# A change to a kernel

A Trainium2 kernel in Tile for eight cores. Each change is traced through the code before it is run; then its result is given, and at the end why.

## The inputs

From the reference program:

~~~python
D_MODEL = 1024
BATCH = 1
SEQ = 1024
DEPTH = 1
GRID_W = 64
CTX_LEN = 256
N_MOD = 6
EPS = 1e-6
NEG_INF = -1e30
HEAD_DIM = 64
NA_WIDTH = D_MODEL // 2
NA_HEADS = NA_WIDTH // HEAD_DIM
LRU_WIDTH = D_MODEL // 4
LRU_HEADS = 4
LRU_BLOCK = LRU_WIDTH // LRU_HEADS
SC_WIDTH = D_MODEL - NA_WIDTH - LRU_WIDTH
COL_Q = 0
COL_K = COL_Q + NA_WIDTH
COL_V = COL_K + NA_WIDTH
COL_RX = COL_V + NA_WIDTH
COL_RG = COL_RX + LRU_WIDTH
COL_SB = COL_RG + LRU_WIDTH
COL_SC = COL_SB + SC_WIDTH
COL_SX = COL_SC + SC_WIDTH
IN_WIDTH = COL_SX + SC_WIDTH
LRU_CONV = 4
LRU_CONV_LEFT = 2
RG_C = 8.0
SC_CONV = 3
SC_CONV_LEFT = 1
WIN_R = 8
WIN_C = 16
Q_COLS = 16
K_COLS = 32
N_EXPERTS = 16
N_GROUPS = 4
E_PER_GROUP = N_EXPERTS // N_GROUPS
TOP_K = 2
D_EXPERT = 512
kernel_name = 'hybrid_na_rglru_shortconv_moe_dit'
~~~

The reference program's inputs, by name, type and shape, before any split over the cores:

~~~text
x: bfloat16 [1, 1024, 1024]
c: bfloat16 [1, 1024]
ctx: bfloat16 [1, 256, 1024]
c_ctx: bfloat16 [1024]
w_ada: bfloat16 [1, 1024, 6144]
b_ada: bfloat16 [1, 6144]
norm_mix_g: bfloat16 [1, 1024]
w_in: bfloat16 [1, 1024, 2816]
lru_conv_w: bfloat16 [1, 4, 256]
lru_conv_b: bfloat16 [1, 256]
rg_w: bfloat16 [1, 2, 2, 4, 64, 64]
rg_b: bfloat16 [1, 2, 2, 256]
rg_lam: bfloat16 [1, 2, 256]
na_rpb: bfloat16 [1, 8, 15, 31]
sc_conv_w: bfloat16 [1, 3, 256]
sc_conv_b: bfloat16 [1, 256]
mix_out_g: bfloat16 [1, 1024]
w_out: bfloat16 [1, 1024, 1024]
norm_ffn_g: bfloat16 [1, 1024]
w_router: bfloat16 [1024, 16]
b_router: bfloat16 [16]
w_gate: bfloat16 [1, 16, 1024, 512]
w_up: bfloat16 [1, 16, 1024, 512]
w_down: bfloat16 [1, 16, 512, 1024]
final_g: bfloat16 [1024]
~~~

## The kernel

This version passes the check below. Parts that the changes do not touch are left out, as marked.

~~~python
import numpy as np
import ml_dtypes
import concourse.bass as bass
from concourse import mybir
A = mybir.AluOpType
F = mybir.ActivationFunctionType
X = mybir.AxisListType.X
bf = mybir.dt.bfloat16
f32 = mybir.dt.float32
f32r = mybir.dt.float32r
ALL = ("core_a", "core_b", "hbm")
G8 = [list(range(8))]
CAP = 48
NSL = CAP // 16
NEG = -1e30
DBG = False
def input_shard_spec():
    return {
        "x": (None, ALL, None),
        "ctx": (None, ALL, None),
        "c": (None, ALL),
        "c_ctx": (ALL,),
        "w_ada": (None, ALL, None),
        "w_in": (None, ALL, None),
        "lru_conv_w": (None, None, ("core_a", "core_b")),
        "lru_conv_b": (None, ("core_a", "core_b")),
        "rg_w": (None, None, None, ("core_a", "core_b"), None, "hbm"),
        "rg_b": (None, None, None, ALL),
        "rg_lam": (None, None, ALL),
        "na_rpb": (None, ALL, None, None),
        "sc_conv_w": (None, None, ALL),
        "sc_conv_b": (None, ALL),
        "w_gate": (None, ALL, None, None),
        "w_up": (None, ALL, None, None),
        "w_down": (None, ALL, None, None),
    }
KC0 = [0, 8, 24, 32]
COLCLS = [0, 1, 1, 2]
def _consts():
    b16 = lambda a: np.ascontiguousarray(a).astype(ml_dtypes.bfloat16)
    ident = np.eye(128)
    upper = np.triu(np.ones((128, 128)), 1)
    grp = np.zeros((128, 128))
# ... lines 44 to 46 left out
    iota = np.tile(np.arange(1, CAP + 1), (128, 1))
    addi = np.zeros((128, 128))
    for a in range(2):
        for b in range(2):
            addi[a * 64 : a * 64 + 64, b * 64 : b * 64 + 64] = np.eye(64)
    pack = b16(np.concatenate([ident, upper, grp, iota, addi], axis=1))
    sel = np.zeros((8, 128, 64))
    for c in range(8):
# ... lines 55 to 58 left out
    for rh in range(2):
        for cb in (0, 1, 3):
            m = np.full((8, 16, 12, 32), NEG)
            for r_ in range(8):
                row = rh * 8 + 7 - r_
                r0 = min(max(row - 4, 0), 8)
                for c_ in range(16):
                    col = cb * 16 + 15 - c_
                    c0 = min(max(col - 8, 0), 48)
                    for j in range(12):
                        kr = rh * 4 + j
# ... lines 70 to 72 left out
            masks[:, rh * 3 + COLCLS[cb], :] = m.reshape(128, 384)
    return pack, b16(sel), b16(masks)
def kernel(tc, ins, outs):
    nc = tc.nc
    V, S, P, T, Y = nc.vector, nc.scalar, nc.gpsimd, nc.tensor, nc.sync
# ... lines 78 to 82 left out
    def dbg(name, ap, shape, dt):
        if DBG:
            d = nc.dram_tensor(name, list(shape), dt)
            Y.dma_start(out=d[:], in_=ap)
    with tc.sbuf_pool(name="per", bufs=1) as per, tc.psum_pool(name="ps", bufs=2) as ps:
        def mm():
            return ps.tile([128, 512], f32, tag="mm", name="mm")
        def big():
            return ps.tile([128, 1024], f32, tag="s", name="s")
        def tt():
            return ps.tile([128, 1024], bf, tag="t", name="t")
        def tf():
            return ps.tile([128, 512], f32, tag="t", name="tf")
        x_sb = per.tile([128, 1024], bf, name="x_sb")
        idt = per.tile([128, 128], bf, name="idt")
        pack = per.tile([128, pack_np.shape[1] - 128], bf, name="pack")
        wo = per.tile([128, 8, 1024], bf, name="wo")
        wg = per.tile([128, 2, 8, 512], bf, name="wg")
        wu0 = per.tile([128, 8, 512], bf, name="wu0")
        g2b = per.tile([128, 1024], f32, name="g2b")
        af = per.tile([128, 8], f32, name="af")
        sf = per.tile([128, 8], f32, name="sf")
        g5b = per.tile([128, 1024], bf, name="g5b")
        vT = per.tile([128, 64], f32, name="vT")
        vT2 = per.tile([128, 16], f32, name="vT2")
        mhalf = per.tile([128, 1], f32, name="mhalf")
        wrA = per.tile([128, 8, 16], f32, name="wrA")
        cb16 = per.tile([128, 16], f32, name="cb16")
        yr = per.tile([128, 8, 128], f32, name="yr")
        ident = idt[:]
        upper = pack[:, 0:128]
        grp = pack[:, 128:256]
        iota = pack[:, 256 : 256 + CAP]
        addi = pack[:, 256 + CAP : 384 + CAP]
        V.memset(mhalf[:], -0.5)
        identf = per.tile([128, 128], f32, name="identf")
        with tc.sbuf_pool(name="ea", bufs=1) as ea:
            with tc.sbuf_pool(name="e0", bufs=1) as e0:
                ctx_sb = e0.tile([32, 1024], bf, name="ctx_sb")
                vr = e0.tile([64, 128], bf, name="vr")
                vr2 = e0.tile([16, 128], bf, name="vr2")
                wi_raw = e0.tile([128, 2816], bf, name="wi_raw")
                wa = e0.tile([128, 2048], bf, name="wa")
                wa2 = e0.tile([128, 4096], bf, name="wa2")
                sel = ea.tile([128, 64], bf, name="sel")
                V.memset(vr[:], 0.0)
                rs = ea.tile([128, 2], f32, name="rs")
                V.memset(rs[:], 0.0)
                vrb = ea.tile([16, 128], bf, name="vrb")
                V.memset(vr2[:], 0.0)
                rb = ea.tile([1, 832], bf, name="rb")
# ... lines 134 to 140 left out
                P.dma_start(out=vr[0:1, :], in_=ins["c"][:])
                P.dma_start(out=vr[1:2, :], in_=ins["c_ctx"][:].unsqueeze(0))
                P.dma_start(out=vr[56:64, :], in_=ins["norm_mix_g"][0].rearrange("(a b) -> a b", b=128))
                Y.dma_start(out=vr2[0:4, 0:64], in_=ins["lru_conv_w"][0])
# ... lines 145 to 151 left out
                rb_d = nc.dram_tensor("rb_d", [832], bf)
                Y.dma_start(out=rb_d[:].unsqueeze(0), in_=rb[:])
                tb = ea.tile([128, 6, 384], bf, name="tb")
                Y.dma_start(out=vrb[0:8, :], in_=ins["norm_ffn_g"][0].rearrange("(a b) -> a b", b=128))
# ... lines 156 to 159 left out
                rgw = ea.tile([128, 2, 2, 32], bf, name="rgw")
# ... lines 161 to 163 left out
                ms = ea.tile([128, 2], f32, name="ms")
                junk = e0.tile([128, 1024], bf, name="junk")
                V.tensor_copy(identf[:], ident)
                S.activation(junk[:], x_sb[:], F.Square, accum_out=ms[:, 0:1])
                S.activation(junk[0:32, :], ctx_sb[:], F.Square, accum_out=ms[0:32, 1:2])
                for (n, i) in ((128, 0), (32, 1)):
                    V.tensor_scalar(out=rs[0:n, i : i + 1], in0=ms[0:n, i : i + 1], scalar1=1 / 1024, scalar2=1e-6, op0=A.mult, op1=A.add)
                    P.tensor_tensor(out=rs[0:n, i : i + 1], in0=rs[0:n, i : i + 1], in1=mhalf[0:n, :], op=A.pow)
                pt = tt()
                pc = tt()
                for k in range(8):
                    T.transpose(pt[:, k * 128 : k * 128 + 128], x_sb[:, k * 128 : k * 128 + 128], ident)
                    T.transpose(pc[:, k * 32 : k * 32 + 32], ctx_sb[:, k * 128 : k * 128 + 128], ident[0:32, 0:32])
                xs, xT = [], []
                for h in range(2):
                    xs_ = e0.tile([128, 4, 160], bf, name=f"xs{h}")
# ... lines 180 to 182 left out
                    xT.append(ea.tile([128, 8, 640], bf, name=f"xr{h}"))
                def xk(k):
                    return xT[k // 4][:, :, (k % 4) * 160 : (k % 4) * 160 + 160]
                pv = tt()
                T.transpose(pv[:, 0:64], vr[:], ident[0:64, 0:64])
                V.tensor_copy(vT[:], pv[:, 0:64])
                th = ea.tile([128, 2], f32, name="th")
                condf = ea.tile([128, 2], f32, name="condf")
                cond = ea.tile([128, 2, 2], bf, name="cond")
# ... lines 192 to 199 left out
                msend = ea.tile([128, 32], f32, name="msend")
# ... lines 201 to 204 left out
                v2 = ea.tile([128, 16], f32, name="v2")
                V.tensor_copy(v2[:], pv[:, 0:16])
                V.tensor_copy(vT2[:], pv[:, 16:32])
                hb = ea.tile([64, 2], f32, name="hb")
                V.tensor_scalar(out=hb[:], in0=v2[0:64, 5:7], scalar1=0.5, scalar2=None, op0=A.mult)
                sp = ea.tile([64, 4], f32, name="sp")
# ... lines 211 to 216 left out
                sp4 = ea.tile([64, 1], f32, name="sp4")
                V.tensor_scalar(out=sp4[:], in0=sp[:, 3:4], scalar1=-4.0, scalar2=None, op0=A.mult)
                ws = e0.tile([128, 8, 384], bf, name="ws")
# ... lines 220 to 227 left out
                wr = e0.tile([128, 8, 384], bf, name="wr")
                mr = ea.tile([128, 8, 32], f32, name="mr")
                rsg = ea.tile([128, 8, 2], f32, name="rsg")
                with tc.collective(replica_groups=G8, shared_outs=[xT[0][:], xT[1][:], wr[:], mr[:], rsg[:]], sems=5) as cc:
                    AG = "R p f -> S p R f"
# ... lines 233 to 236 left out
                    i4 = cc.remote_dma_broadcast_einops(xT[1][:], xs[1][:].rearrange("p k t -> p (k t)"), remote_sem=cc.sems[4], repeat=AG)
                    cc.wait_inc(cc.sems[0], i0, acquire=[xT[0][:]])
                    cc.wait_inc(cc.sems[1], i1, acquire=[rsg[:]])
                    cc.wait_inc(cc.sems[2], i2, acquire=[mr[:]])
                    cc.wait_inc(cc.sems[3], i3, acquire=[wr[:]])
                    cc.wait_inc(cc.sems[4], i4, acquire=[xT[1][:]])
                rsr = ea.tile([128, 8, 160], f32, name="rsr")
                prs = [tf(), tf()]
# ... lines 245 to 249 left out
                m48 = ea.tile([128, 2, 48], f32, name="m48")
                mred = ea.tile([128, 32], f32, name="mred")
# ... lines 252 to 258 left out
                am = ea.tile([128, 2, 8], f32, name="am")
                shb = ea.tile([128, 2, 8, 2], bf, name="shb")
                V.scalar_tensor_tensor(out=am[:], in0=m48[:, :, 8:16], scalar=1.0, in1=vT[:, 56:64].unsqueeze(1).to_broadcast([128, 2, 8]), op0=A.add, op1=A.mult)
                V.tensor_copy(shb[:, :, :, 0], m48[:, :, 0:8])
                V.tensor_tensor(out=shb[:, :, :, 1], in0=m48[:, :, 0:8], in1=shb[:, :, :, 0], op=A.subtract)
                def gate(ap):
                    V.tensor_scalar(out=ap, in0=am[0 : ap.shape[0], 0, 0:1], scalar1=0.0, scalar2=None, op0=A.mult)
                mk = ea.tile([128, 6, 384], bf, name="mk")
# ... lines 267 to 283 left out
                wl = ea.tile([128, 2, 8, 384], bf, name="wl")
                wc = ea.tile([128, 2, 8, 256], bf, name="wc")
# ... lines 286 to 294 left out
            with tc.sbuf_pool(name="e1", bufs=1, reuse_waits="tile") as e1, tc.sbuf_pool(name="wk", bufs=2, reuse_waits="tile") as wk:
                Qhh = e1.tile([128, 8, 128], bf, name="Qhh")
                Qlo = e1.tile([128, 8, 128], bf, name="Qlo")
                Kst = e1.tile([128, 1280], bf, name="Kst")
                KW = e1.tile([128, 4, 16, 32], bf, name="KW")
                VW = e1.tile([64, 4, 16, 32], f32, name="VW")
                VTc = e1.tile([64, 256], f32, name="VTc")
                ones = e1.tile([128, 128], bf, name="ones")
                VO = e1.tile([128, 18, 128], f32, name="VO")
                P.memset(ones[:], 1.0)
                P.memset(VO[:, :, 64:128], 1.0)
                RXs = e1.tile([128, 1027], bf, name="RXs")
                RXc = e1.tile([128, 259], bf, name="RXc")
                gel = e1.tile([32, 1024], f32, name="gel")
                sb_ = e1.tile([32, 1024], f32, name="sb_")
                CX = e1.tile([32, 1026], f32, name="CX")
                ysend = e1.tile([128, 1024], f32, name="ysend")
                for t_, a, b in ((RXs, 0, 2), (RXs, 1026, 1027), (RXc, 0, 2), (RXc, 258, 259), (CX, 0, 1), (CX, 1025, 1026)):
                    P.memset(t_[:, a:b], 0.0)
                def proj(out, w, c0, c1, rhs):
                    for z in range(2):
                        for k in range(8):
                            T.matmul(out, lhsT=w[:, z, k, c0:c1], rhs=rhs(k), start=z == 0 and k == 0, stop=z == 1 and k == 7)
                def split(dst, src, bias):
                    S.activation(dst[64:128], src, F.Identity, bias=bias)
                    V.scalar_tensor_tensor(out=dst[0:64], in0=src, scalar=bias, in1=dst[64:128], op0=A.add, op1=A.subtract)
                def ksplit(t0, n, ut, bias):
                    S.activation(Kst[0:64, t0 : t0 + n], ut[0:64, 0:n], F.Identity, bias=bias)
                    V.scalar_tensor_tensor(out=Kst[64:128, t0 : t0 + n], in0=ut[0:64, 0:n], scalar=bias, in1=Kst[0:64, t0 : t0 + n], op0=A.add, op1=A.subtract)
                rsc = rsr[:, :, 128:160]
                def lat_mm(i, h):
                    pu = mm()
                    proj(pu[:], wl, i * 128, i * 128 + 128, lambda k: xk(k)[:, h * 4 : h * 4 + 4, 0:128])
                    return pu
                def lat(i, pus=None):
                    for h in range(2):
                        t0 = h * 512
                        pu = pus[h] if pus else lat_mm(i, h)
                        ut = wk.tile([128, 512], f32, name="ut")
# ... lines 334 to 373 left out
                msend2 = ea.tile([128, 32], f32, name="msend2")
                V.tensor_reduce(out=msend2[:], in_=pm[:, 0:64].rearrange("p (m a) -> p m a", a=2), axis=X, op=A.add)
                mr2 = ea.tile([128, 8, 32], f32, name="mr2")
                with tc.collective(replica_groups=G8, shared_outs=[mr2[:]], sems=1) as cc:
                    (recv,) = cc.sems
                    inc = cc.remote_dma_broadcast_einops(mr2[:], msend2[:], remote_sem=recv, repeat="R p f -> S p R f")
                    cc.wait_inc(recv, inc, acquire=[mr2[:]])
                bu = ea.tile([128, 5], f32, name="bu")
                bu2 = ea.tile([128, 5], f32, name="bu2")
# ... lines 383 to 388 left out
                ut = wk.tile([128, 512], f32, name="ut")
                V.tensor_tensor(out=ut[64:128, 0:256].rearrange("p (r t) -> p r t", t=32), in0=pu[64:128, 0:256].rearrange("p (r t) -> p r t", t=32), in1=rsc[64:128], op=A.mult)
                split(RXc[:, 2:258], ut[64:128, 0:256], bu[64:128, 4:5])
                diag = e1.tile([128, 4, 128], bf, name="diag")
                for k in range(4):
                    P.tensor_scalar(out=diag[:, k, :], in0=addi, scalar1=v2[:, k : k + 1], scalar2=None, op0=A.mult)
                rx = e1.tile([128, 1280], bf, name="rx")
# ... lines 396 to 401 left out
                bb = e1.tile([64, 1280], f32, name="bb")
                ti = e1.tile([64, 1280], f32, name="ti")
                tr = e1.tile([64, 1280], f32, name="tr")
                sq = e1.tile([64, 1280], f32, name="sq")
# ... lines 406 to 431 left out
                ut = wk.tile([128, 512], f32, name="ut")
# ... lines 433 to 448 left out
                def scores(i):
# ... lines 450 to 457 left out
                    nm = wk.tile([128, 1], f32, name="nm")
                    V.tensor_reduce(out=nm[:], in_=s[:, 256:896], axis=X, op=A.max, negate=True)
                    dg = wk.tile([128, 128], bf, name="dg")
                    V.tensor_scalar(out=dg[:], in0=ident, scalar1=nm[:], scalar2=None, op0=A.mult)
                    return dg
                def attend(i, dg, yp):
# ... lines 464 to 473 left out
                    pT = wk.tile([128, 640], f32, name="pT")
                    S.activation(pT[:], s[:, 0:640], F.Exp)
                    for b in range(5):
                        v_ = VO[:, cb * 4 + rh + b, :] if b < 3 else VO[:, 13 + b, :]
                        T.matmul(yp[:, cb * 128 : cb * 128 + 128], lhsT=v_, rhs=pT[:, b * 128 : b * 128 + 128], start=b == 0, stop=b == 4)
                dgs = [scores(0)]
                for i in range(8):
                    if i % 4 == 0:
                        yp = mm()
                    if i < 7:
                        dgs.append(scores(i + 1))
                    attend(i, dgs[i], yp)
                    rh, cb = i // 4, i % 4
                    y_ = yp[:, cb * 128 : cb * 128 + 128]
                    rc = wk.tile([64, 128], f32, name="rc")
# ... lines 489 to 501 left out
                sc = e1.tile([32, 1024], f32, name="sc")
# ... lines 503 to 506 left out
                dbg("d_ysend", ysend[:], [128, 1024], f32)
                with tc.collective(replica_groups=G8, shared_outs=[yr[:]], sems=1) as cc:
                    (recv,) = cc.sems
                    inc = cc.remote_dma_broadcast_einops(yr[:], ysend[:], remote_sem=recv, rearrange="R p (S f) -> S p R f")
                    cc.wait_inc(recv, inc, acquire=[yr[:]])
                mred2 = ea.tile([128, 32], f32, name="mred2")
                V.tensor_reduce(out=mred2[:], in_=mr2[:].rearrange("p r c -> p c r"), axis=X, op=A.add)
                V.tensor_tensor(out=m48[:, 0, 16:48], in0=mred2[:], in1=vT[:, 24:56], op=A.add)
                m48b = ea.tile([128, 8], bf, name="m48b")
                V.tensor_copy(m48b[:], m48[:, 0, 40:48])
                V.tensor_copy(sf[:], m48[:, 0, 24:32])
                for ci, dst in enumerate((g2b, g5b)):
                    pr = big()
                    for k in range(8):
                        if ci == 0:
                            T.matmul(pr[:, k * 128 : k * 128 + 128], lhsT=m48[:, 0, 16 + k : 17 + k].to_broadcast([128, 128]), rhs=identf[:], start=True, stop=True)
                        else:
                            T.matmul(pr[:, k * 128 : k * 128 + 128], lhsT=m48b[:, k : k + 1].to_broadcast([128, 128]), rhs=ident, start=True, stop=True)
                    for h in range(2):
                        S.copy(dst[:, h * 512 : h * 512 + 512], pr[:, h * 512 : h * 512 + 512])
            V.tensor_copy(wo[:, 0, 0:1], bu[:, 0:1])
            V.tensor_copy(wu0[:, 0, 0:1], bu[:, 0:1])
            for j in range(2):
                V.tensor_copy(wg[:, j, 0, 0:1], bu[:, 0:1])
            for (a, n, lo) in ((0, 64, 0), (64, 32, 512), (96, 32, 768)):
                Y.dma_start(out=wo[a : a + n], in_=ins["w_out"][0, lo : lo + 8 * n].rearrange("(r p) d -> p r d", p=n))
            for j in range(2):
                Y.dma_start(out=wg[:, j], in_=ins["w_gate"][0, j].rearrange("(k p) n -> p k n", p=128))
                if j == 0:
                    Y.dma_start(out=wu0[:], in_=ins["w_up"][0, 0].rearrange("(k p) n -> p k n", p=128))
            wrb = ea.tile([128, 8, 16], bf, name="wrb")
            wrf = ea.tile([128, 8, 16], f32, name="wrf")
            Y.dma_start(out=wrb[:], in_=ins["w_router"][:].rearrange("(k p) e -> p k e", p=128))
            P.tensor_copy(wrf[:], wrb[:])
            V.scalar_tensor_tensor(out=af[:], in0=m48[:, 0, 32:40], scalar=1.0, in1=vT2[:, 0:8], op0=A.add, op1=A.mult)
            P.tensor_tensor(out=wrA[:], in0=wrf[:], in1=af[:].unsqueeze(2).to_broadcast([128, 8, 16]), op=A.mult)
            brt = ea.tile([1, 16], bf, name="brt")
            Y.dma_start(out=brt[:], in_=ins["b_router"][:].unsqueeze(0))
            pcr = mm()
            for k in range(8):
                T.matmul(pcr[0:1, 0:16], lhsT=m48[:, 0, 24 + k : 25 + k], rhs=wrf[:, k, :], start=k == 0, stop=k == 7)
            crow = ea.tile([1, 16], f32, name="crow")
            V.tensor_tensor(out=crow[:], in0=pcr[0:1, 0:16], in1=brt[:], op=A.add)
            onesf = ea.tile([1, 128], f32, name="onesf")
            V.memset(onesf[:], 1.0)
            pcr2 = mm()
            T.matmul(pcr2[:, 0:16], lhsT=onesf[:], rhs=crow[:], start=True, stop=True)
            V.tensor_copy(cb16[:], pcr2[:, 0:16])
        with tc.sbuf_pool(name="la", bufs=1, reuse_waits="tile") as la, tc.sbuf_pool(name="lw", bufs=2, reuse_waits="tile") as lw:
            wd = la.tile([128, 8, 1024], bf, name="wd")
            wu1 = la.tile([128, 8, 512], bf, name="wu1")
            Y.dma_start(out=wu1[:], in_=ins["w_up"][0, 1].rearrange("(k p) n -> p k n", p=128))
            fgb = la.tile([128, 1024], bf, name="fgb")
            for j in range(2):
                Y.dma_start(out=wd[:, 4 * j : 4 * j + 4], in_=ins["w_down"][0, j].rearrange("(k p) n -> p k n", p=128))
            Y.dma_start(out=fgb[:], in_=ins["final_g"][:].partition_broadcast(128))
            y2 = la.tile([128, 8, 128], f32r, name="y2")
            grpf = la.tile([128, 128], f32r, name="grpf")
            P.tensor_copy(grpf[:], grp)
            S.activation(y2[:, 0:4], yr[:, 0:4], F.Square)
            V.tensor_tensor(out=y2[:, 4:8], in0=yr[:, 4:8], in1=yr[:, 4:8], op=A.mult)
            pg = mm()
            for r in range(8):
                T.matmul(pg[:, 0:128], lhsT=grpf[:], rhs=y2[:, r, :], start=r == 0, stop=r == 7)
            rg = la.tile([128, 128], f32, name="rg")
            V.tensor_scalar(out=rg[:], in0=pg[:, 0:128], scalar1=1e-6, scalar2=None, op0=A.add)
            S.activation(rg[:], rg[:], F.Sqrt)
            V.reciprocal(rg[:], rg[:])
            yh = la.tile([128, 2, 8, 128], bf, name="yh")
            yf = la.tile([128, 8, 128], f32, name="yf")
# ... lines 577 to 580 left out
            x1 = la.tile([128, 1024], f32, name="x1")
            for h in range(2):
                o_ = slice(h * 512, h * 512 + 512)
                po = mm()
                for r in range(8):
                    for z in range(2):
                        T.matmul(po[:], lhsT=yh[:, z, r, :], rhs=wo[:, r, o_], start=z == 0 and r == 0, stop=z == 1 and r == 7)
                V.tensor_tensor(out=x1[:, o_], in0=po[:], in1=g2b[:, o_], op=A.mult)
                V.tensor_tensor(out=x1[:, o_], in0=x1[:, o_], in1=x_sb[:, o_], op=A.add)
            dbg("d_x1", x1[:], [128, 1024], f32)
            st = la.tile([128, 8], f32, name="st")
            jk = la.tile([128, 1024], bf, name="jk")
            S.activation(jk[:], x1[:], F.Square, accum_out=st[:, 0:1])
            V.tensor_scalar(out=st[:, 1:2], in0=st[:, 0:1], scalar1=1 / 1024, scalar2=1e-6, op0=A.mult, op1=A.add)
            P.tensor_tensor(out=st[:, 1:2], in0=st[:, 1:2], in1=mhalf[:], op=A.pow)
            px = big()
            for k in range(8):
                T.transpose(px[:, k * 128 : k * 128 + 128], x1[:, k * 128 : k * 128 + 128], identf[:])
            x1T = la.tile([128, 1024], f32, name="x1T")
            for h in range(2):
                V.tensor_copy(x1T[:, h * 512 : h * 512 + 512], px[:, h * 512 : h * 512 + 512])
            pl = mm()
            for k in range(8):
                T.matmul(pl[:, 0:16], lhsT=x1T[:, k * 128 : k * 128 + 128], rhs=wrA[:, k, :], start=k == 0, stop=k == 7)
            lg = la.tile([128, 16], f32, name="lg")
            V.scalar_tensor_tensor(out=lg[:], in0=pl[:, 0:16], scalar=st[:, 1:2], in1=cb16[:], op0=A.mult, op1=A.add)
            h2 = la.tile([128, 1024], bf, name="h2")
            S.activation(h2[:], x1[:], F.Copy, scale=st[:, 1:2])
            dbg("d_lg", lg[:], [128, 16], f32)
            V.tensor_reduce(out=st[:, 2:3], in_=lg[:], axis=X, op=A.max, negate=True)
            ex = la.tile([128, 4, 4], f32, name="ex")
            S.activation(ex[:].rearrange("p a b -> p (a b)"), lg[:], F.Exp, bias=st[:, 2:3])
            m1 = la.tile([128, 4], f32, name="m1")
            m2 = la.tile([128, 4], f32, name="m2")
            e2 = la.tile([128, 4, 4], f32, name="e2")
            gs = la.tile([128, 4], f32, name="gs")
            sl = la.tile([128, 4, 4], f32, name="sl")
            wt = la.tile([128, 4, 4], f32, name="wt")
            V.tensor_reduce(out=m1[:], in_=ex[:], axis=X, op=A.max)
            V.tensor_tensor(out=e2[:], in0=ex[:], in1=m1[:].unsqueeze(2).to_broadcast([128, 4, 4]), op=A.is_equal)
            V.scalar_tensor_tensor(out=e2[:], in0=e2[:], scalar=-4.0, in1=ex[:], op0=A.mult, op1=A.add)
            V.tensor_reduce(out=m2[:], in_=e2[:], axis=X, op=A.max)
            V.tensor_tensor(out=gs[:], in0=m1[:], in1=m2[:], op=A.add)
            V.tensor_reduce(out=st[:, 3:4], in_=gs[:], axis=X, op=A.max)
            V.tensor_scalar(out=gs[:], in0=gs[:], scalar1=st[:, 3:4], scalar2=None, op0=A.is_ge)
            V.tensor_tensor(out=sl[:], in0=ex[:], in1=m2[:].unsqueeze(2).to_broadcast([128, 4, 4]), op=A.is_ge)
            V.tensor_tensor(out=sl[:], in0=sl[:], in1=gs[:].unsqueeze(2).to_broadcast([128, 4, 4]), op=A.mult)
            V.reciprocal(st[:, 4:5], st[:, 3:4])
            V.scalar_tensor_tensor(out=wt[:], in0=ex[:], scalar=st[:, 4:5], in1=sl[:], op0=A.mult, op1=A.mult)
            slb = la.tile([128, 16], bf, name="slb")
            V.tensor_copy(slb[:], sl[:].rearrange("p a b -> p (a b)"))
            pp_ = mm()
            T.matmul(pp_[:, 0:16], lhsT=upper, rhs=slb[:], start=True, stop=True)
            p1 = la.tile([128, 16], bf, name="p1")
            V.scalar_tensor_tensor(out=p1[:], in0=pp_[:, 0:16], scalar=1.0, in1=sl[:].rearrange("p a b -> p (a b)"), op0=A.add, op1=A.mult)
            D = la.tile([128, 16, CAP], bf, name="D")
            V.tensor_tensor(out=D[:], in0=iota.unsqueeze(1).to_broadcast([128, 16, CAP]), in1=p1[:].unsqueeze(2).to_broadcast([128, 16, CAP]), op=A.is_equal)
            dbg("d_wt", wt[:].rearrange("p a b -> p (a b)"), [128, 16], f32)
            xg = []
            for hf in range(2):
                xd = la.tile([128, 8, 4, 2 * CAP], bf, name=f"xd{hf}")
                for d4 in range(4):
                    dt_ = hf * 4 + d4
                    pd = big()
                    for h in range(2):
                        T.matmul(pd[:, h * 512 : h * 512 + 8 * CAP], lhsT=h2[:, dt_ * 128 : dt_ * 128 + 128], rhs=D[:, h * 8 : h * 8 + 8, :], start=True, stop=True)
                    for h in range(2):
                        src = pd[:, h * 512 : h * 512 + 8 * CAP].rearrange("p (s f) -> p s f", s=4)
                        dst = xd[:, h * 4 : h * 4 + 4, d4, :]
                        if h == 0:
                            V.tensor_scalar(out=dst, in0=src, scalar1=af[:, dt_ : dt_ + 1], scalar2=sf[:, dt_ : dt_ + 1], op0=A.mult, op1=A.add)
                        else:
                            S.activation(dst, src, F.Identity, bias=sf[:, dt_ : dt_ + 1], scale=af[:, dt_ : dt_ + 1])
                xg_ = la.tile([128, 8, 8 * CAP], bf, name=f"xg{hf}")
                with tc.collective(replica_groups=G8, shared_outs=[xg_[:]], sems=1) as cc:
                    (recv,) = cc.sems
                    inc = cc.remote_dma_broadcast_einops(xg_[:], xd[:].rearrange("p s d f -> p s (d f)"), remote_sem=recv, rearrange="R p S f -> S p R f")
                    cc.wait_inc(recv, inc, acquire=[xg_[:]])
                xg.append(xg_)
            Dw = la.tile([128, 2, NSL, 8, 16], bf, name="Dw")
            pw = tt()
            for j in range(2):
                P.tensor_tensor(
                    out=Dw[:, j].rearrange("p t r s -> p r t s"),
                    in0=D[:].rearrange("p (r j) (t s) -> p j r t s", j=2, s=16)[:, j],
                    in1=wt[:].rearrange("p a b -> p (a b)").rearrange("p (r j) -> p j r", j=2)[:, j].unsqueeze(2).unsqueeze(3).to_broadcast([128, 8, NSL, 16]),
                    op=A.mult,
                )
                for t in range(NSL):
                    i = j * NSL + t
                    T.transpose(pw[:, i * 128 : i * 128 + 128], Dw[:, j, t].rearrange("p r s -> p (r s)"), ident)
            Wt = la.tile([128, 2 * NSL, 128], bf, name="Wt")
            V.tensor_copy(Wt[:].rearrange("p a b -> p (a b)"), pw[:, 0 : 2 * NSL * 128])
            yg = []
            for j in range(2):
                hid = la.tile([128, 4, NSL, 8, 16], bf, name=f"hid{j}")
                for m in range(4):
                    pgu = big()
                    for w_, o in ((wg[:, j], 0), ((wu0, wu1)[j], 512)):
                        for k in range(8):
                            d0 = (k % 4) * 2 * CAP + j * CAP
                            T.matmul(pgu[:, o : o + 8 * CAP], lhsT=w_[:, k, m * 128 : m * 128 + 128], rhs=xg[k // 4][:, :, d0 : d0 + CAP], start=k == 0, stop=k == 7)
                    sg = lw.tile([128, 8 * CAP], bf, name="sg")
                    S.activation(sg[:], pgu[:, 0 : 8 * CAP], F.Silu)
                    V.tensor_tensor(
                        out=hid[:, m].rearrange("p t r s -> p r t s"),
                        in0=sg[:].rearrange("p (r t s) -> p r t s", r=8, s=16),
                        in1=pgu[:, 512 : 512 + 8 * CAP].rearrange("p (r t s) -> p r t s", r=8, s=16),
                        op=A.mult,
                    )
                ye = la.tile([128, NSL, 1024], bf, name=f"ye{j}")
                for t in range(NSL):
                    for h in range(2):
                        pq = mm()
                        for m in range(4):
                            T.matmul(pq[:], lhsT=hid[:, m, t].rearrange("p r s -> p (r s)"), rhs=wd[:, j * 4 + m, h * 512 : h * 512 + 512], start=m == 0, stop=m == 3)
                        V.tensor_tensor(out=ye[:, t, h * 512 : h * 512 + 512], in0=pq[:], in1=g5b[:, h * 512 : h * 512 + 512], op=A.mult)
                yg_ = la.tile([128, NSL, 1024], bf, name=f"yg{j}")
                with tc.collective(replica_groups=G8, shared_outs=[yg_[:]], sems=1) as cc:
                    (recv,) = cc.sems
                    inc = cc.remote_dma_broadcast_einops(
                        yg_[:].rearrange("p t d -> p (t d)"), ye[:].rearrange("p t d -> p (t d)"), remote_sem=recv, rearrange="R (S a) f -> S (R a) f"
                    )
                    cc.wait_inc(recv, inc, acquire=[yg_[:]])
                yg.append(yg_)
            pf = big()
            for h in range(2):
                for i in range(2 * NSL):
                    T.matmul(pf[:, h * 512 : h * 512 + 512], lhsT=Wt[:, i, :], rhs=yg[i // NSL][:, i % NSL, h * 512 : h * 512 + 512], start=i == 0, stop=i == 2 * NSL - 1)
            st2 = la.tile([128, 4], f32, name="st2")
            x2 = la.tile([128, 1024], f32, name="x2")
            for h in range(2):
                o_ = slice(h * 512, h * 512 + 512)
                V.tensor_tensor(out=x2[:, o_], in0=pf[:, o_], in1=x1[:, o_], op=A.add)
                S.activation(jk[:, o_], x2[:, o_], F.Square, accum_out=st2[:, h : h + 1])
                V.tensor_tensor(out=x1[:, o_], in0=x2[:, o_], in1=fgb[:, o_], op=A.mult)
            V.tensor_tensor(out=st2[:, 2:3], in0=st2[:, 0:1], in1=st2[:, 1:2], op=A.add)
            V.tensor_scalar(out=st2[:, 2:3], in0=st2[:, 2:3], scalar1=1 / 1024, scalar2=1e-6, op0=A.mult, op1=A.add)
            P.tensor_tensor(out=st2[:, 2:3], in0=st2[:, 2:3], in1=mhalf[:], op=A.pow)
            ob = la.tile([128, 1024], bf, name="ob")
            V.tensor_scalar(out=ob[:, 0:512], in0=x1[:, 0:512], scalar1=st2[:, 2:3], scalar2=None, op0=A.mult)
            S.activation(ob[:, 512:1024], x1[:, 512:1024], F.Copy, scale=st2[:, 2:3])
            oe = la.tile([128, 8, 1024], bf, name="oe")
            with tc.collective(replica_groups=G8, shared_outs=[oe[:]], sems=1) as cc:
                (recv,) = cc.sems
                inc = cc.remote_dma_broadcast_einops(oe[:], ob[:], remote_sem=recv, repeat="R p f -> S p R f")
                cc.wait_inc(recv, inc, acquire=[oe[:]])
            Y.dma_start(out=outs[0][0].rearrange("(r p) d -> p r d", p=128), in_=oe[:])
~~~

## The check

Each version is built for the chip and then run in the instruction-level simulator with its race detector on. The run must end, and the outputs must be finite and agree with the reference within bounds. A version can fail by a data race, a semaphore race, a deadlock, NaN or inf, wrong values, a read of memory that it has not written, or a refusal by the build. The simulator fills memory that was never written with NaN and refuses most reads of bytes that still belong to an earlier tile. Tile gives a tile its slot at its first write; tiles of one tag take their slots in the order in which the code first writes them, while other ready work may be reordered; a deadlock over slots is found when the kernel is built.

## Change 1, to the kernel above

~~~diff
--- before.py
+++ after.py
@@ -10,8 +10,8 @@
 f32r = mybir.dt.float32r
 ALL = ("core_a", "core_b", "hbm")
 G8 = [list(range(8))]
-CAP = 48
-NSL = CAP // 16
+CAP = 40
+ROUNDS = ((40, 16), (56, 40), (96, 40))
 NEG = -1e30
 DBG = False
 def input_shard_spec():
@@ -633,80 +633,128 @@
             T.matmul(pp_[:, 0:16], lhsT=upper, rhs=slb[:], start=True, stop=True)
             p1 = la.tile([128, 16], bf, name="p1")
             V.scalar_tensor_tensor(out=p1[:], in0=pp_[:, 0:16], scalar=1.0, in1=sl[:].rearrange("p a b -> p (a b)"), op0=A.add, op1=A.mult)
-            D = la.tile([128, 16, CAP], bf, name="D")
-            V.tensor_tensor(out=D[:], in0=iota.unsqueeze(1).to_broadcast([128, 16, CAP]), in1=p1[:].unsqueeze(2).to_broadcast([128, 16, CAP]), op=A.is_equal)
             dbg("d_wt", wt[:].rearrange("p a b -> p (a b)"), [128, 16], f32)
-            xg = []
-            for hf in range(2):
-                xd = la.tile([128, 8, 4, 2 * CAP], bf, name=f"xd{hf}")
-                for d4 in range(4):
-                    dt_ = hf * 4 + d4
-                    pd = big()
-                    for h in range(2):
-                        T.matmul(pd[:, h * 512 : h * 512 + 8 * CAP], lhsT=h2[:, dt_ * 128 : dt_ * 128 + 128], rhs=D[:, h * 8 : h * 8 + 8, :], start=True, stop=True)
-                    for h in range(2):
-                        src = pd[:, h * 512 : h * 512 + 8 * CAP].rearrange("p (s f) -> p s f", s=4)
-                        dst = xd[:, h * 4 : h * 4 + 4, d4, :]
-                        if h == 0:
-                            V.tensor_scalar(out=dst, in0=src, scalar1=af[:, dt_ : dt_ + 1], scalar2=sf[:, dt_ : dt_ + 1], op0=A.mult, op1=A.add)
-                        else:
-                            S.activation(dst, src, F.Identity, bias=sf[:, dt_ : dt_ + 1], scale=af[:, dt_ : dt_ + 1])
-                xg_ = la.tile([128, 8, 8 * CAP], bf, name=f"xg{hf}")
-                with tc.collective(replica_groups=G8, shared_outs=[xg_[:]], sems=1) as cc:
-                    (recv,) = cc.sems
-                    inc = cc.remote_dma_broadcast_einops(xg_[:], xd[:].rearrange("p s d f -> p s (d f)"), remote_sem=recv, rearrange="R p S f -> S p R f")
-                    cc.wait_inc(recv, inc, acquire=[xg_[:]])
-                xg.append(xg_)
-            Dw = la.tile([128, 2, NSL, 8, 16], bf, name="Dw")
-            pw = tt()
-            for j in range(2):
-                P.tensor_tensor(
-                    out=Dw[:, j].rearrange("p t r s -> p r t s"),
-                    in0=D[:].rearrange("p (r j) (t s) -> p j r t s", j=2, s=16)[:, j],
-                    in1=wt[:].rearrange("p a b -> p (a b)").rearrange("p (r j) -> p j r", j=2)[:, j].unsqueeze(2).unsqueeze(3).to_broadcast([128, 8, NSL, 16]),
-                    op=A.mult,
-                )
-                for t in range(NSL):
-                    i = j * NSL + t
-                    T.transpose(pw[:, i * 128 : i * 128 + 128], Dw[:, j, t].rearrange("p r s -> p (r s)"), ident)
-            Wt = la.tile([128, 2 * NSL, 128], bf, name="Wt")
-            V.tensor_copy(Wt[:].rearrange("p a b -> p (a b)"), pw[:, 0 : 2 * NSL * 128])
-            yg = []
-            for j in range(2):
-                hid = la.tile([128, 4, NSL, 8, 16], bf, name=f"hid{j}")
-                for m in range(4):
-                    pgu = big()
-                    for w_, o in ((wg[:, j], 0), ((wu0, wu1)[j], 512)):
-                        for k in range(8):
-                            d0 = (k % 4) * 2 * CAP + j * CAP
-                            T.matmul(pgu[:, o : o + 8 * CAP], lhsT=w_[:, k, m * 128 : m * 128 + 128], rhs=xg[k // 4][:, :, d0 : d0 + CAP], start=k == 0, stop=k == 7)
-                    sg = lw.tile([128, 8 * CAP], bf, name="sg")
-                    S.activation(sg[:], pgu[:, 0 : 8 * CAP], F.Silu)
-                    V.tensor_tensor(
-                        out=hid[:, m].rearrange("p t r s -> p r t s"),
-                        in0=sg[:].rearrange("p (r t s) -> p r t s", r=8, s=16),
-                        in1=pgu[:, 512 : 512 + 8 * CAP].rearrange("p (r t s) -> p r t s", r=8, s=16),
-                        op=A.mult,
-                    )
-                ye = la.tile([128, NSL, 1024], bf, name=f"ye{j}")
-                for t in range(NSL):
-                    for h in range(2):
-                        pq = mm()
-                        for m in range(4):
-                            T.matmul(pq[:], lhsT=hid[:, m, t].rearrange("p r s -> p (r s)"), rhs=wd[:, j * 4 + m, h * 512 : h * 512 + 512], start=m == 0, stop=m == 3)
-                        V.tensor_tensor(out=ye[:, t, h * 512 : h * 512 + 512], in0=pq[:], in1=g5b[:, h * 512 : h * 512 + 512], op=A.mult)
-                yg_ = la.tile([128, NSL, 1024], bf, name=f"yg{j}")
-                with tc.collective(replica_groups=G8, shared_outs=[yg_[:]], sems=1) as cc:
-                    (recv,) = cc.sems
-                    inc = cc.remote_dma_broadcast_einops(
-                        yg_[:].rearrange("p t d -> p (t d)"), ye[:].rearrange("p t d -> p (t d)"), remote_sem=recv, rearrange="R (S a) f -> S (R a) f"
-                    )
-                    cc.wait_inc(recv, inc, acquire=[yg_[:]])
-                yg.append(yg_)
-            pf = big()
-            for h in range(2):
-                for i in range(2 * NSL):
-                    T.matmul(pf[:, h * 512 : h * 512 + 512], lhsT=Wt[:, i, :], rhs=yg[i // NSL][:, i % NSL, h * 512 : h * 512 + 512], start=i == 0, stop=i == 2 * NSL - 1)
+            onesb = la.tile([128, 128], bf, name="onesb")
+            P.memset(onesb[:], 1.0)
+            pcn = mm()
+            T.matmul(pcn[:, 0:16], lhsT=onesb[:], rhs=slb[:], start=True, stop=True)
+            cm = la.tile([128, 1], f32, name="cm")
+            V.tensor_reduce(out=cm[:], in_=pcn[:, 0:16], axis=X, op=A.max)
+            cmr = la.tile([128, 8], f32, name="cmr")
+            cmi = la.tile([128, 1], mybir.dt.int32, name="cmi")
+            def moe_send(base, n, with_counts):
+                D = la.tile([128, 16, n], bf, name="D")
+                if base:
+                    pb1 = la.tile([128, 16], bf, name="pb1")
+                    V.tensor_scalar(out=pb1[:], in0=p1[:], scalar1=-float(base), scalar2=None, op0=A.add)
+                else:
+                    pb1 = p1
+                V.tensor_tensor(out=D[:], in0=iota[:, 0:n].unsqueeze(1).to_broadcast([128, 16, n]), in1=pb1[:].unsqueeze(2).to_broadcast([128, 16, n]), op=A.is_equal)
+                xg = []
+                for hf in range(2):
+                    xd = la.tile([128, 8, 4, 2 * n], bf, name=f"xd{hf}")
+                    for d4 in range(4):
+                        dt_ = hf * 4 + d4
+                        pd = big()
+                        for h in range(2):
+                            T.matmul(pd[:, h * 512 : h * 512 + 8 * n], lhsT=h2[:, dt_ * 128 : dt_ * 128 + 128], rhs=D[:, h * 8 : h * 8 + 8, :], start=True, stop=True)
+                        for h in range(2):
+                            src = pd[:, h * 512 : h * 512 + 8 * n].rearrange("p (s f) -> p s f", s=4)
+                            dst = xd[:, h * 4 : h * 4 + 4, d4, :]
+                            if h == 0:
+                                V.tensor_scalar(out=dst, in0=src, scalar1=af[:, dt_ : dt_ + 1], scalar2=sf[:, dt_ : dt_ + 1], op0=A.mult, op1=A.add)
+                            else:
+                                S.activation(dst, src, F.Identity, bias=sf[:, dt_ : dt_ + 1], scale=af[:, dt_ : dt_ + 1])
+                    xg_ = la.tile([128, 8, 8 * n], bf, name=f"xg{hf}")
+                    outs_ = [xg_[:]] + ([cmr[:]] if with_counts and hf == 0 else [])
+                    with tc.collective(replica_groups=G8, shared_outs=outs_, sems=len(outs_)) as cc:
+                        inc = cc.remote_dma_broadcast_einops(xg_[:], xd[:].rearrange("p s d f -> p s (d f)"), remote_sem=cc.sems[0], rearrange="R p S f -> S p R f")
+                        if len(outs_) > 1:
+                            inc2 = cc.remote_dma_broadcast_einops(cmr[:].unsqueeze(2), cm[:], remote_sem=cc.sems[1], repeat="R p f -> S p R f")
+                        cc.wait_inc(cc.sems[0], inc, acquire=[xg_[:]])
+                        if len(outs_) > 1:
+                            cc.wait_inc(cc.sems[1], inc2, acquire=[cmr[:]])
+                    xg.append(xg_)
+                tiles = [(o, min(16, n - o)) for o in range(0, n, 16)]
+                nt = len(tiles)
+                Wt = la.tile([128, 2 * nt, 128], bf, name="Wt" if with_counts else "Wtx")
+                for j in range(2):
+                    pw = tt()
+                    Dw = la.tile([128, 8 * n], bf, name=f"Dw{j}")
+                    for (o, z) in tiles:
+                        P.tensor_tensor(
+                            out=Dw[:, 8 * o : 8 * o + 8 * z].rearrange("p (r s) -> p r s", r=8),
+                            in0=D[:].rearrange("p (r j) s -> p j r s", j=2)[:, j, :, o : o + z],
+                            in1=wt[:].rearrange("p a b -> p (a b)").rearrange("p (r j) -> p j r", j=2)[:, j].unsqueeze(2).to_broadcast([128, 8, z]),
+                            op=A.mult,
+                        )
+                    for t, (o, z) in enumerate(tiles):
+                        T.transpose(pw[0 : 8 * z, t * 128 : t * 128 + 128], Dw[:, 8 * o : 8 * o + 8 * z], ident)
+                        V.tensor_copy(Wt[0 : 8 * z, j * nt + t, :], pw[0 : 8 * z, t * 128 : t * 128 + 128])
+                return xg, Wt, tiles
+            def moe_experts(n, xg, tiles, x=""):
+                nt = len(tiles)
+                yg = []
+                for j in range(2):
+                    hid = la.tile([128, 4, 8 * n], bf, name=f"hid{j}")
+                    for m in range(4):
+                        pgu = big()
+                        for w_, o in ((wg[:, j], 0), ((wu0, wu1)[j], 512)):
+                            for k in range(8):
+                                d0 = (k % 4) * 2 * n + j * n
+                                T.matmul(pgu[:, o : o + 8 * n], lhsT=w_[:, k, m * 128 : m * 128 + 128], rhs=xg[k // 4][:, :, d0 : d0 + n], start=k == 0, stop=k == 7)
+                        sg = lw.tile([128, 8 * n], bf, name="sg")
+                        S.activation(sg[:], pgu[:, 0 : 8 * n], F.Silu)
+                        for (o, z) in tiles:
+                            V.tensor_tensor(
+                                out=hid[:, m, 8 * o : 8 * o + 8 * z].rearrange("p (r s) -> p r s", r=8),
+                                in0=sg[:].rearrange("p (r s) -> p r s", r=8)[:, :, o : o + z],
+                                in1=pgu[:, 512 : 512 + 8 * n].rearrange("p (r s) -> p r s", r=8)[:, :, o : o + z],
+                                op=A.mult,
+                            )
+                    ye = la.tile([128, nt, 1024], bf, name=f"ye{j}")
+                    for t, (o, z) in enumerate(tiles):
+                        for h in range(2):
+                            pq = mm()
+                            for m in range(4):
+                                T.matmul(pq[0 : 8 * z, :], lhsT=hid[:, m, 8 * o : 8 * o + 8 * z], rhs=wd[:, j * 4 + m, h * 512 : h * 512 + 512], start=m == 0, stop=m == 3)
+                            V.tensor_tensor(out=ye[0 : 8 * z, t, h * 512 : h * 512 + 512], in0=pq[0 : 8 * z, :], in1=g5b[0 : 8 * z, h * 512 : h * 512 + 512], op=A.mult)
+                    yg_ = la.tile([128, nt, 1024], bf, name=f"yg{j}{x}")
+                    nf = n // 16
+                    with tc.collective(replica_groups=G8, shared_outs=[yg_[:]], sems=1) as cc:
+                        (recv,) = cc.sems
+                        inc = cc.remote_dma_broadcast_einops(
+                            yg_[:, 0:nf].rearrange("p t d -> p (t d)"), ye[:, 0:nf].rearrange("p t d -> p (t d)"), remote_sem=recv, rearrange="R (S a) f -> S (R a) f"
+                        )
+                        if n % 16:
+                            q = 8 * (n % 16)
+                            inc = inc + cc.remote_dma_broadcast_einops(yg_[0:q, nf], ye[0:q, nf], remote_sem=recv, rearrange="R (S a) f -> S (R a) f")
+                        cc.wait_inc(recv, inc, acquire=[yg_[:]])
+                    yg.append(yg_)
+                return yg
+            def moe_combine(yg, Wt, tiles):
+                nt = len(tiles)
+                pf = big()
+                for h in range(2):
+                    for i in range(2 * nt):
+                        q = 8 * tiles[i % nt][1]
+                        T.matmul(pf[:, h * 512 : h * 512 + 512], lhsT=Wt[0:q, i, :], rhs=yg[i // nt][0:q, i % nt, h * 512 : h * 512 + 512], start=i == 0, stop=i == 2 * nt - 1)
+                return pf
+            def moe_extra(rounds):
+                if not rounds:
+                    return
+                (base, n), rest = rounds[0], rounds[1:]
+                with tc.If(peak > base):
+                    xg, Wt, tiles = moe_send(base, n, False)
+                    pf = moe_combine(moe_experts(n, xg, tiles, "x"), Wt, tiles)
+                    V.tensor_tensor(out=x1[:], in0=pf[:], in1=x1[:], op=A.add)
+                    moe_extra(rest)
+            xg, Wt, tiles = moe_send(0, CAP, True)
+            V.tensor_reduce(out=cmi[:], in_=cmr[:], axis=X, op=A.max)
+            yg = moe_experts(CAP, xg, tiles)
+            peak = nc.values_load(cmi[0:1, 0:1], min_val=0, max_val=128, skip_runtime_bounds_check_because="a count of 128 tokens")
+            moe_extra(ROUNDS)
+            pf = moe_combine(yg, Wt, tiles)
             st2 = la.tile([128, 4], f32, name="st2")
             x2 = la.tile([128, 1024], f32, name="x2")
             for h in range(2):
~~~

### Trace

1. The diff in order.
 - `CAP` goes 48 to 40, `NSL` is removed, and `ROUNDS = ((40,16),(56,40),(96,40))` is added. `iota`, `pack` and the `addi` offset depend on `CAP`.
 - New `onesb`, `pcn` (tag "mm"), `cm`, `cmr`, `cmi`: the largest expert count.
 - `moe_send`: `D`, `pb1`, `xd0/1`, `xg0/1`, `Dw0/1`, `Wt`/`Wtx`, PSUM tags "s" and "t", and a second collective semaphore in round 0.
 - `moe_experts`: `hid`, `sg`, `ye`, `yg{j}{x}`, with one or two remote DMAs on `recv`.
 - `moe_combine`: `pf` in tag "s".
 - `moe_extra`: nested `tc.If(peak > base)`, adding to `x1`.

2. Constants. The pack is ident 128, upper 128, grp 128, iota 40, addi 128. After ident is split off, iota is `pack[:, 256:296]` and addi is `296:424`. Both the concatenation and the slices use `CAP`, so they move together. The largest `n` is 40, so `iota[:, 0:n]` stays inside. No printed line outside the replaced block uses `NSL`. Part of `_consts` is left out and is not guessed at.

3. Does every token position fall in one round? `p1` is position plus one for a chosen expert, 0 otherwise, at most 128. Round 0 matches 1..40. With base 40, `pb1 = p1 - 40` matches 41..56. Base 56 gives 57..96, and base 96 gives 97..136. Unchosen entries become negative and match nothing. Integers to 128 and their differences are exact in bf16. No gap, no overlap.

4. The tiling at n=40: `tiles = [(0,16),(16,16),(32,8)]`, nt=3. `Dw` columns for the tiles are 0:128, 128:256, 256:320, filling 8*40 = 320. The transposes write `pw[0:128, 0:128]`, `pw[0:128, 128:256]` and `pw[0:64, 256:384]`. The copy takes the same rows to `Wt[0:8*z, j*3+t, :]`. Rows 64..127 of `Wt[:, 2]` and `Wt[:, 5]` stay unwritten. Does the combine read them? It sets `q = 8 * tiles[i % nt][1]`, which is 64 for i=2 and i=5, and slices `Wt[0:q, ...]` and `yg[...][0:q, ...]`. Only written rows are read. At n=16, nt=1 and q=128.

5. Send and gate shapes. `pd[:, h*512 : h*512+320]` keeps each half in its own bank; `(s f)` with s=4 gives f=80, equal to the last dim of `xd`. `d0 = (k % 4)*80 + j*40`; the last trip, k=7, j=1, gives 280:320 of the 320-wide `xg`. `pgu` uses 0:320 and 512:832, two banks. `hid` takes columns r*40+s in slices `o:o+z`: z=16, 16, 8 cover all 320. Each `V.tensor_tensor` has one PSUM input, within the Trainium skill's PSUM limit for VectorE. The GpSimd multiply reads only `D` and `wt` in SBUF.

6. The row order over the exchange. `ye` row r*z+s is source rank r, slot s. `"R (S a) f -> S (R a) f"` sends rank r its z rows and lands them at row R*z+s for expert core R. `Wt` row r*z+s comes from expert 2r+j. For the last tile q=64, so a=8, and both sides use z=8. The row maps agree.

7. Can the wait on `recv` pass early? Its two DMAs at n=40 cover `ye[:, 0:2]` and `ye[0:64, 2]`; `inc = inc + ...` makes the one wait ask for the sum. The Trainium skill's DMA page warns that with two DMAs on one semaphore an intermediate value proves nothing about either; only the full total does. The wait is for the full total, and nothing consumes an intermediate value. The sources are disjoint and `ye` rows 64..127 of tile 2 are not sent, so no unwritten bytes are read. At n=16, `n % 16` is 0 and one DMA remains. That the returned increments add as numbers is the builder's behaviour and is not printed.

8. The count. `onesb` and `slb` are both bf16, giving every row of `pcn` the 16 local counts in fp32. `cm` is their max, at most 128. `cmr[:].unsqueeze(2)` is [128,8,1], filled by all eight ranks on `cc.sems[1]`, with its own `wait_inc` acquiring `cmr`. `cmi` reduces max to int32 after that wait; a max of small whole numbers loses nothing. `values_load` reads the written element `cmi[0:1, 0:1]`.

9. Could cores take different branches and leave a collective short of peers? Each core takes the max over the same eight gathered values, so `peak` is the same on all of them. Either all enter `peak > 40` or none. A nested test has a higher base and uses the same `peak`, so skipping the outer round never loses an inner one.

10. Slots across rounds, bufs=1. Base tiles still live after the Ifs are `Wt` and `yg0/yg1`; the extra rounds use "Wtx" and "yg0x/yg1x". `D`, `xd`, `xg`, `Dw`, `hid`, `ye` are reused, and their base readers end in `moe_send(0, ...)` and `moe_experts(CAP, ...)`, emitted before the first If. In a nested round, "Wtx" and "yg0x" were last read by `moe_combine`, issued before `moe_extra(rest)`. No slot waits for a reader that comes later. `xg` is written by peers while older readers may run elsewhere; it is named in `shared_outs` and acquired, so the collective owns that handshake, whose inside is not printed.

11. PSUM. Tags "mm" 2 banks, "s" 4, "t" 2: 8 in all. `pcn` is read by one reduce, `pw` is copied tile by tile, and `pf` of an extra round is consumed before the nested call. The base `pf` is allocated after the Ifs. The K=64 matmuls in `pf` write the same 128 output rows as the K=128 ones, start at row 0, and `start` stands only on i=0, so the accumulation is whole. `x1 = pf + x1` spans two banks in one VectorE read, which the Trainium skill's advanced-details page allows on trn2.

12. Space. Replaced tiles: before 61,440 bytes with `sg` doubled; after, `D` 1,280, `xd` 10,240, `xg` 10,240, `onesb` 256, `Dw` 1,280, `Wt`+`Wtx` 3,072, `hid` 5,120, `ye` 12,288, `yg` 12,288, `ygx` 12,288, `sg` 1,280, small tiles about 100: about 69,700. The other printed `la` tiles come to about 75,700 and `per` to about 55,800, so about 201,200 of the about 208 KiB usable. More than 5 KiB remains, four `la` lines being unseen.

13. Values. The residual `x1` takes the extra rounds before `x2 = pf + x1`; `h2` and the router logits were issued from the old `x1` earlier. A skipped round adds nothing, and none is needed when `peak <= base`.

14. Weighing. No printed line gives a certain fault. The riskiest new access is the peers' write of reused `xg` inside the If, closed by `shared_outs=outs_` with `acquire=[xg_[:]]` and by a `peak` common to all cores. The doubt left is whether the builder accepts a collective inside a nested conditional. If that failed, a build refusal or a hang would be met first. The forecast is a pass.

Verdict before the run: it passes the check (chance of passing: 68 in 100).

### Result

The version passed the check.

## Why change 1 passed

A near version deadlocked:

~~~text
concourse.bass_interp.DeadlockException: Deadlock detected!
Tile Wt_1739 (needed by I-1682, BassTileConditionalBlock from kernel.py::747) is waiting for a slot of tag 'Wt' (without tag= or offset=, a tile's tag is its name) of pool 'la' (bufs=1); all of that tag's slots are held by Wt_1387.
If the tiles on a line above must be live at the same time, raise bufs= for their tag or give some of them another tag.
Core 0, ins I-2671, InstMatmult from kernel.py::741 deadlocked waiting for instruction I-2299, InstMatmult from kernel.py::741 to start in instruction I-2671
[cut]
~~~

From that version to this one:

~~~diff
--- before.py
+++ after.py
@@ -678,5 +678,5 @@
                 tiles = [(o, min(16, n - o)) for o in range(0, n, 16)]
                 nt = len(tiles)
-                Wt = la.tile([128, 2 * nt, 128], bf, name="Wt")
+                Wt = la.tile([128, 2 * nt, 128], bf, name="Wt" if with_counts else "Wtx")
                 for j in range(2):
                     pw = tt()
@@ -693,5 +693,5 @@
                         V.tensor_copy(Wt[0 : 8 * z, j * nt + t, :], pw[0 : 8 * z, t * 128 : t * 128 + 128])
                 return xg, Wt, tiles
-            def moe_experts(n, xg, tiles):
+            def moe_experts(n, xg, tiles, x=""):
                 nt = len(tiles)
                 yg = []
@@ -720,5 +720,5 @@
                                 T.matmul(pq[0 : 8 * z, :], lhsT=hid[:, m, 8 * o : 8 * o + 8 * z], rhs=wd[:, j * 4 + m, h * 512 : h * 512 + 512], start=m == 0, stop=m == 3)
                             V.tensor_tensor(out=ye[0 : 8 * z, t, h * 512 : h * 512 + 512], in0=pq[0 : 8 * z, :], in1=g5b[0 : 8 * z, h * 512 : h * 512 + 512], op=A.mult)
-                    yg_ = la.tile([128, nt, 1024], bf, name=f"yg{j}")
+                    yg_ = la.tile([128, nt, 1024], bf, name=f"yg{j}{x}")
                     nf = n // 16
                     with tc.collective(replica_groups=G8, shared_outs=[yg_[:]], sems=1) as cc:
@@ -747,5 +747,5 @@
                 with tc.If(peak > base):
                     xg, Wt, tiles = moe_send(base, n, False)
-                    pf = moe_combine(moe_experts(n, xg, tiles), Wt, tiles)
+                    pf = moe_combine(moe_experts(n, xg, tiles, "x"), Wt, tiles)
                     V.tensor_tensor(out=x1[:], in0=pf[:], in1=x1[:], op=A.add)
                     moe_extra(rest)
~~~

The easiest place to break is a tile that stays live across the conditional rounds. The base `Wt` and `yg0`, `yg1` are written before `moe_extra(ROUNDS)` and read after it, by `pf = moe_combine(yg, Wt, tiles)`. Pool `la` has bufs=1, so a second first write under the same tag inside an If needs a slot whose release depends on a reader that comes after that If.

The near version did this: its message says `Wt_1739`, needed by a `BassTileConditionalBlock`, waits for the one slot of tag 'Wt', held by `Wt_1387`. `Wt_1387` is the base `Wt` and `Wt_1739` that of a round (read from the order; the message names only the pair). The rule, which the message's advice fits: a tag's slot passes on only after its holder's last reader, so both tiles live at once need separate tags or more bufs.

Here `name="Wt" if with_counts else "Wtx"` gives the rounds their own tag, and `yg{j}{x}` with "x" does so for `yg`. That `yg` alone would also have deadlocked is likely, not run. Nested rounds may share "Wtx" and "yg0x" because each round's `moe_combine` and add precede `moe_extra(rest)`. `D`, `xg`, `hid` and `ye` may keep shared tags: their base readers come before the first If. Nothing here was run on a chip.

The trace in hindsight. The forecast was right. Step 10 decided it: it named `Wt` and `yg0/yg1` as the tiles still live after the Ifs and the separate tags as what closes the risk, which is what the near version's deadlock shows.

Step 12 is false: "about 75,700" for the other printed `la` tiles; they sum to 75,232 bytes, about 75,300 padded, so the total is about 200,800, not "about 201,200". The margin is about 12,200 bytes, so the step's "More than 5 KiB remains" holds, four `la` lines unseen.

The pass settles in the simulator the open doubts of steps 7 and 14: the two increments add, and the builder accepts a collective inside a nested If. Step 10 left the `xg` handshake to the collective, a guess about its inside.

To carry over. When a round is repeated inside a conditional between a tile's write and its last read, check that every tile live across the conditional has a tag of its own (or that its tag has bufs enough), and that tiles sharing a tag have had their last reader before the next round's first write.
